# A change to a kernel

A Trainium2 kernel in Tile. Each change is traced through the code before it is run; then its result is given, and at the end why.

## The reference

~~~python
import numpy as np
def setup_inputs():
    batch, seq_len, hidden_dim = 8, 1024, 1024
    intermediate_dim = 4 * hidden_dim
    return {
        "x": np.random.randn(batch, seq_len, hidden_dim).astype(np.float32),
        "w1": np.random.randn(hidden_dim, intermediate_dim).astype(np.float32),
        "w2": np.random.randn(intermediate_dim, hidden_dim).astype(np.float32),
    }
def reference(x: np.ndarray, w1: np.ndarray, w2: np.ndarray) -> np.ndarray:
    h = x @ w1
    h = 0.5 * h * (1 + np.tanh(np.sqrt(2 / np.pi) * (h + 0.044715 * h ** 3)))
    return (h @ w2).astype(np.float32)
import numpy as _np_drawn
_drawn = setup_inputs
def setup_inputs():
    _np_drawn.random.seed(129880786)
    return _drawn()
~~~

## The kernel

This version passes the check below.

~~~python
from contextlib import ExitStack
import concourse.bass as bass
import concourse.tile as tile
from concourse import bass_utils, mybir
from concourse.masks import make_identity
from concourse._compat import with_exitstack
F32 = mybir.dt.float32
DT = mybir.dt.float16
GT = mybir.dt.float16
GELU = mybir.ActivationFunctionType.Gelu_apprx_tanh
ADD = mybir.AluOpType.add
SUB = mybir.AluOpType.subtract
P = 128
B_TERMS = {
    1: ("11", SUB, "22"),
    2: ("11", None, None),
    3: ("12", ADD, "22"),
    4: ("21", ADD, "11"),
    5: ("22", None, None),
    6: ("11", ADD, "12"),
    7: ("21", ADD, "22"),
}
A_TERMS = {
    1: ("11", "22"),
    2: ("21", "22"),
    3: ("11", None),
    4: ("22", None),
    5: ("12", "11"),
    6: ("21", "11"),
    7: ("12", "22"),
}
SUMS = (4, 1, 3, 7, 6)
PLAIN = (2, 5)
BLOCKS = ("21", "11", "22", "12")
MADE_INNER = (6, 7)
FROM_2 = (2,)
IN_M1 = ({}, {2: (5, 0), 8: (5, 1)}, {0: (1, 0), 2: (1, 1), 4: (3, 0), 6: (3, 1)})
INNER = MADE_INNER + FROM_2 + (1, 3, 5)
IN_PLACE = (6, 7)
ORDER = (4, 5, 1, 2, 3, 7, 6)
FILL = (
    {(3, 2): 1, (3, 3): 2, (6, 0): 2, (6, 1): 1, (6, 2): 2, (6, 3): 2},
    {(7, 2): 1, (7, 3): 1, (3, 0): 1, (3, 1): 1, (3, 2): 1, (3, 3): 2, (6, 0): 1, (6, 1): 1, (6, 2): 2, (6, 3): 2},
)
W_TERMS = {1: "11", 2: "21", 3: "22"}
W_SUMS = {1: (5, "12", SUB, "11"), 2: (6, "22", SUB, 1), 3: (7, "22", SUB, "12"), 4: (4, "21", SUB, 2)}
S_TERMS = {1: "11", 2: "12", 4: "22"}
S_SUMS = {1: (5, "21", ADD, "22"), 2: (6, 1, SUB, "11"), 3: (7, "11", SUB, "21"), 4: (3, "12", SUB, 2)}
EARLY = ((1, "11"), (1, "21"), (2, "11"), (2, "21"), (6, "11"), (6, "21"))
W_ORDER = (1, 2, 6, 5, 7, 3, 4)
def slots(table):
    return {(int(k[0]), int(k[1])): v.split() for k, v in (row.split(":") for row in table.split(";"))}
FILL_2 = slots("""00:x122 x112 a11 a12 a13 a14 x222 x212 x622 x612 x621 x611
    ;11:x522;13:a21;14:a22;15:a23;16:a24;17:x521
    ;21:u0 u1;23:a31 u2;24:a32;25:a33;26:a34;27:u3 x511
    ;31:x512;32:d11;33:a51;34:a52;35:a53;36:a54;37:d22 d21 d12
    ;51:e11 e22;53:a61 e21;54:a62;55:a63;56:a64;57:e12 x721
    ;61:x722 x711;62:x712 m11;63:a71;64:a72;65:a73 m22;66:a74;67:m21 m12
    ;71:f11 f12;72:f21 f22;73:n5;74:n1;75:n2;76:n7;77:n6""".replace("\n    ", ""))
@with_exitstack
def kernel_body(
    ctx: ExitStack,
    tc: tile.TileContext,
    x: bass.AP,
    w1: bass.AP,
    w2: bass.AP,
    out: bass.AP,
):
    nc = tc.nc
    x2 = x.flatten_outer_dims()
    out2 = out.flatten_outer_dims()
    T, H = x2.shape
    _, I = w1.shape
    _, O = w2.shape
    SB = 1024
    HT = SB // 2
    NSB = T // SB
    KH = H // P // 2
    NI = I // P // 2
    OH = O // 2
    NQ = HT // P
    QC = 4
    QW = QC * P
    HALF = QC * OH // 2
    up = ctx.enter_context(tc.tile_pool(name="up", bufs=26))
    gp = ctx.enter_context(tc.tile_pool(name="gp", bufs=1))
    gcp = ctx.enter_context(tc.tile_pool(name="gcp", bufs=4))
    tp = ctx.enter_context(tc.tile_pool(name="tp", bufs=10))
    consts = ctx.enter_context(tc.tile_pool(name="consts", bufs=1))
    dram = ctx.enter_context(tc.tile_pool(name="dram", bufs=1, space=bass.MemoryType.DRAM))
    xdram = ctx.enter_context(tc.tile_pool(name="xdram", bufs=2, space=bass.MemoryType.DRAM))
    pp = ctx.enter_context(tc.tile_pool(name="pp", bufs=8, space=bass.MemoryType.PSUM))
    w1v = w1.rearrange("(k p) (b i) -> b p k i", p=P, b=2)
    w2v = w2.rearrange("(a c p) (b o) -> b a p c o", a=2, p=P, b=2)
    w1_d = [dram.tile([P, 7, KH * QW], DT, name=f"w1_d{q}") for q in range(NI // QC)]
    raw_d = [dram.tile([P, 4, KH * QW], DT, name=f"raw_d{q}") for q in range(NI // QC)]
    in_d = {m: dram.tile([P, 4, NI // 2, OH // 2], DT, name=f"in_d{m}") for m in INNER}
    w2_d = [dram.tile([P, 7, QC * OH], DT, name=f"w2_d{q}") for q in range(NI // QC)]
    raw2_d = [dram.tile([P, 4, QC * OH], DT, name=f"raw2_d{q}") for q in range(NI // QC)]
    def psum():
        return pp.tile([P, HT], F32, name="ps")
    def temp():
        return tp.tile([P, HT], F32, name="tmp")
    def unit(rows, cols):
        return up.tile([P, rows, cols], DT, name="u")
    def tt(out, in0, in1, op, pin=False):
        i = nc.vector.tensor_tensor(out=out, in0=in0, in1=in1, op=op)
        if pin:
            tc.keep_in_program_order(i)
    def chunks(t):
        return t.rearrange("p o (c n) -> p o c n", c=QC)
    def flat(t):
        return t.rearrange("p a b -> p (a b)")
    def load_in_order(out, in_, **kw):
        return tc.keep_in_program_order(nc.sync.dma_start(out=out, in_=in_, **kw))
    def act_copy(out, in_):
        tc.keep_in_program_order(nc.scalar.copy(out=out, in_=in_))
    def pool_copy(out, in_):
        pool_last[0] = nc.gpsimd.tensor_copy(out=out, in_=in_)
    pool_last = [None]
    def columns(t, c, n=1):
        h, c = divmod(c, 2)
        return t[:, h * KH:(h + 1) * KH, c * P:(c + n) * P]
    gelu_last = [None]
    def cast_in(dst, src, cast, staged=False, view=lambda st: st):
        if staged:
            st = up.tile([P] + list(src.shape[1:]), F32, name="u")
        else:
            st = gcp.tile([P] + list(src.shape[1:]), F32, name="gc")
        load_in_order(st, src)
        cast(out=dst, in_=view(st))
    class MadeQuad:
        def __init__(self, q, first, store):
            self.q, self.first, self.store, self.ops = q, first, store, {}
            self.raw = {f"{a}{b}": unit(2 * KH, 2 * P) for b in (1, 2) for a in (2, 1)}
            for m in PLAIN:
                self.ops[m] = self.raw[B_TERMS[m][0]]
            if not first:
                for b, t in self.raw.items():
                    nc.sync.dma_start(out=flat(t), in_=raw_d[q][:, BLOCKS.index(b), :])
        def load(self):
            for b, t in self.raw.items():
                k0 = (int(b[0]) - 1) * KH
                halves = t.rearrange("p (h k) n -> p k h n", h=2)
                for k in range(0, KH, 2):
                    cast_in(
                        halves[:, k:k + 2],
                        w1v[int(b[1]) - 1, :, k0 + k:k0 + k + 2, self.q * QW:(self.q + 1) * QW],
                        nc.scalar.copy if k else pool_copy,
                        view=lambda st: st.rearrange("p k (h n) -> p k h n", h=2),
                    )
        def load_cols(self, c, n):
            cs = slice(c * P, (c + n) * P)
            kn = 2 * KH // n
            for b in range(2):
                cast = pool_copy if b and c else nc.scalar.copy
                for k in range(2 * KH - kn, -1, -kn):
                    st = gcp.tile([P, kn, n * P], F32, name="gc")
                    load_in_order(st, w1v[b, :, k:k + kn, cs])
                    for a in range(k // KH, (k + kn) // KH):
                        cast(
                            out=columns(self.raw[f"{a + 1}{b + 1}"], c, n),
                            in_=st[:, a * KH - k:(a + 1) * KH - k, :],
                        )
            return c, n
        def sum(self, m, cols=None, pin=False):
            u, op, v = B_TERMS[m]
            if m not in self.ops:
                self.ops[m] = unit(2 * KH, 2 * P)
            out, in0, in1 = (
                t if cols is None else columns(t, *cols)
                for t in (self.ops[m], self.raw[u], self.raw[v])
            )
            tt(out, in0, in1, op, pin or not self.first)
            if self.store:
                self.stored = nc.gpsimd.dma_start(out=w1_d[self.q][:, m - 1, :], in_=flat(self.ops[m]))
        def chunk(self, m, c):
            return columns(self.ops[m], c % QC)
        def keep_raw(self):
            for b, t in self.raw.items():
                load_in_order(raw_d[self.q][:, BLOCKS.index(b), :], flat(t))
    def stored(d, raw, m):
        return raw[:, BLOCKS.index(B_TERMS[m][0]), :] if m in PLAIN else d[:, m - 1, :]
    class StoredHalf:
        def __init__(self, i):
            q, h = divmod(i, 2)
            self.ops = {}
            n = KH * 2 * P
            for k, m in enumerate(ORDER):
                if k % 2 == 0:
                    two = up.tile([P, 2, KH, 2 * P], DT, name="u")
                self.ops[m] = two[:, k % 2]
                nc.sync.dma_start(
                    out=self.ops[m].rearrange("p k n -> p (k n)"),
                    in_=stored(w1_d[q], raw_d[q], m)[:, h * n:(h + 1) * n],
                )
        def chunk(self, m, c):
            return self.ops[m][:, :, c % 2 * P:(c % 2 + 1) * P]
    def load_pieces(m):
        pieces = []
        for q in range(NI // QC):
            pieces.append(unit(2, HALF))
            nc.sync.dma_start(out=flat(pieces[q]), in_=stored(w2_d[q], raw2_d[q], m))
        return pieces
    class XOps(dict):
        def __init__(self, blocks):
            self.blocks = blocks
            self[3], self[4] = blocks["11"], blocks["22"]
        def make(self, *ms, cols=slice(None), pin=False, over=False):
            for m in ms:
                u, v = A_TERMS[m]
                if m not in self:
                    self[m] = self.blocks[u] if over and m in IN_PLACE else unit(KH, HT)
                tt(self[m][:, :, cols], self.blocks[u][:, :, cols], self.blocks[v][:, :, cols], SUB, pin)
    def x_blocks():
        return {b: unit(KH, HT) for b in ("22", "21", "12", "11")}
    def keep_clock(bank, n):
        for _ in range(n):
            tc.keep_in_program_order(
                nc.tensor.matmul(bank, lhsT=idle[:, :P], rhs=idle, start=True, stop=True)
            )
    def x_first():
        identity = consts.tile([P, P], F32, name="identity")
        make_identity(nc, identity)
        idle_bank = psum()
        keep_clock(idle_bank, 7)
        blocks = x_blocks()
        xs = XOps(blocks)
        for a in (1, 0):
            for q in range(NQ):
                r0 = a * HT + q * P
                xn = up.tile([P, 2, HT], F32, name="u")
                load_in_order(flat(xn), x2[r0:r0 + P, :])
                for k in (1, 0):
                    ps = psum()
                    for j in range(KH):
                        nc.tensor.matmul(
                            ps[:, j * P:(j + 1) * P],
                            lhsT=xn[:, k, j * P:(j + 1) * P],
                            rhs=identity,
                            is_transpose=True,
                            start=(j == 0),
                            stop=(j == KH - 1),
                        )
                    nc.scalar.copy(
                        out=blocks[f"{a + 1}{k + 1}"][:, :, q * P:(q + 1) * P],
                        in_=ps.rearrange("p (j t) -> p j t", t=P),
                    )
                keep_clock(idle_bank, 2 if a else (1, 1, 1, 12)[q])
                if a == 0 and q == 1:
                    xs.make(5, 1, 7, 6, cols=slice(0, HT // 2))
            if a:
                xs.make(2)
        return xs
    def x_cast(s, after, rows=range(0, SB, P), xb=None):
        if xb is None:
            xb = xdram.tile([SB, H], DT, name="xb")
        with tc.issue_after(after.ins):
            for q in rows:
                nc.gpsimd.dma_start(out=xb[q:q + P, :], in_=x2[s * SB + q:s * SB + q + P, :])
        return xb
    def x_cast_paced(s, g_chunk, q, xb):
        mark = nc.gpsimd.tensor_copy(out=pace, in_=g_chunk[:, :2])
        return x_cast(s, mark, range(q * P, (q + 2) * P, P), xb)
    def x_transpose(xb, dma, blocks=None, which=range(4)):
        blocks = blocks or x_blocks()
        for b, t in [list(blocks.items())[i] for i in which]:
            a, k = int(b[0]) - 1, int(b[1]) - 1
            for j in range(KH):
                dma(
                    t[:, j, :],
                    xb[a * HT:(a + 1) * HT, (k * KH + j) * P:(k * KH + j + 1) * P],
                    transpose=True,
                )
        return blocks
    def matmul1(xs, sb, quads):
        g = {b: gp.tile([P, NI, HT], GT, name=f"g{b}") for b in ("11", "12", "21", "22")}
        def product(bank, w, m, first, last):
            source, c = w
            ops = source.chunk(m, c)
            for k in range(KH):
                nc.tensor.matmul(
                    bank,
                    lhsT=ops[:, k, :],
                    rhs=xs[m][:, k, :],
                    start=(first and k == 0),
                    stop=(k == KH - 1),
                    skip_group_check=not first,
                )
        def gelu(b, c, src):
            gelu_last[0] = nc.scalar.activation(out=g[b][:, c, :], in_=src, func=GELU)
        late = None
        def finish(c, w, q, s2):
            product(q, w, 6, False, True)
            c22 = temp()
            tt(c22, q, s2, ADD)
            gelu("22", c, c22)
        more, splits = [], []
        xb = [None]
        early = {1: {}, 2: {}, 6: {}}
        blocks = None
        def ahead(q, step):
            if q == NI // QC:
                return
            if step == 0:
                quad = MadeQuad(q, sb == 0, sb == 1)
                quads.append(quad)
                if sb == 0:
                    quad.load()
                    quads[q - 1].keep_raw()
            for m in ((), (4,), (1, 3), (7, 6))[step]:
                quads[q].sum(m)
        if sb == 0:
            quads.append(MadeQuad(0, True, False))
            rest = slice(HT // 2, HT)
            xs.make(5, cols=rest)
            cs = quads[0].load_cols(0, 1)
            quads[0].sum(4, cs)
            for m in (1, 3, 7, 6):
                if m != 3:
                    xs.make(m, cols=rest)
                quads[0].sum(m, cs)
            for c, n in ((1, 1), (2, 2)):
                more.append(quads[0].load_cols(c, n))
        for c in range(NI):
            q, j = divmod(c, QC)
            if sb > 1:
                if c % 2 == 0:
                    quads += [StoredHalf(i) for i in range(len(quads), min(c // 2 + 3, NI // 2))]
                w = quads[c // 2], c
            else:
                if j == 0:
                    ahead(q + 1, 0)
                w = quads[q], c
            pb, qb = psum(), psum()
            product(pb, w, 4, True, False)
            v = temp()
            nc.scalar.copy(out=v, in_=pb)
            product(qb, w, 5, True, False)
            u = temp()
            tt(u, v, qb, SUB)
            if late is not None:
                finish(*late)
            rb = psum()
            product(rb, w, 1, True, False)
            s = temp()
            tt(s, u, rb, ADD)
            if sb == 0 and c < 2:
                for m in SUMS:
                    quads[0].sum(m, more[c], True)
            product(pb, w, 2, False, True)
            gelu("21", c, pb)
            s2 = temp()
            tt(s2, s, pb, SUB)
            product(qb, w, 3, False, False)
            gelu("12", c, qb)
            product(rb, w, 7, False, True)
            c11 = temp()
            tt(c11, u, rb, ADD)
            gelu("11", c, c11)
            late = (c, w, qb, s2)
            if sb < 2 and j:
                ahead(q + 1, j)
            if sb < 3:
                if c in IN_M1[sb]:
                    splits += split_in_m1(*IN_M1[sb][c])
                while splits and sb == 2:
                    splits.pop(0)()
                if c in (5, 6, 7, 8, 11, 12, 13, 14) and sb == 1:
                    splits.pop(0)()
            if 1 < sb < NSB - 1:
                if c in (1, 3, 5, 7):
                    xb[0] = x_cast_paced(sb + 1, g["12"][:, c, :], c - 1, xb[0])
                if c == 9:
                    blocks = x_blocks()
                if c > 8 and c % 2:
                    x_transpose(xb[0], load_in_order, blocks, range((c - 9) // 2, (c - 7) // 2))
            if sb > 1 and c >= NI - len(EARLY):
                m, b = EARLY[c - NI + len(EARLY)]
                gu, gv = (inner_block(g[t], b) for t in A_TERMS[m])
                early[m][b] = gu if m in IN_PLACE else unit(NI // 2, HT // 2)
                nc.gpsimd.tensor_tensor(out=early[m][b], in0=gu, in1=gv, op=SUB)
        finish(*late)
        return g, early, None if blocks is None else XOps(blocks)
    def store(sb, b, q, src, **kw):
        r0 = sb * SB + (int(b[0]) - 1) * HT + q * P
        o0 = (int(b[1]) - 1) * OH
        return nc.gpsimd.dma_start(out=out2[r0:r0 + P, o0:o0 + OH], in_=src, **kw)
    def store_quarter(sb, o, b, src):
        r0 = sb * SB + (int(o[0]) - 1) * HT + (int(b[0]) - 1) * HT // 2
        o0 = (int(o[1]) - 1) * OH + (int(b[1]) - 1) * OH // 2
        rows = out2[r0:r0 + HT // 2, o0:o0 + OH // 2].rearrange("(i p) n -> p i n", p=P)
        return nc.sync.dma_start(out=rows, in_=src)
    def store_rows(sb, o, a, src, **kw):
        r0 = sb * SB + (int(o[0]) - 1) * HT + a * HT // 2
        o0 = (int(o[1]) - 1) * OH
        rows = out2[r0:r0 + HT // 2, o0:o0 + OH].rearrange("(i p) n -> p i n", p=P)
        return nc.gpsimd.dma_start(out=rows, in_=src, **kw)
    def matmul2_made(sb, g, keep_w1, xb):
        raw = {b: [] for b in BLOCKS}
        sums = {}
        def late_copy(out, in_):
            with tc.issue_after(gelu_last[0].ins):
                nc.scalar.copy(out=out, in_=in_)
        def bring(bs, cast, staged):
            for q in range(NI // QC):
                for b in bs:
                    t = unit(2, HALF)
                    raw[b].append(t)
                    if sb:
                        load_in_order(flat(t), raw2_d[q][:, BLOCKS.index(b), :])
                        continue
                    for j in range(0, QC, 2):
                        c = q * QC + j
                        cast_in(
                            chunks(t)[:, :, j:j + 2, :],
                            w2v[int(b[1]) - 1, int(b[0]) - 1, :, c:c + 2, :],
                            cast,
                            staged,
                            view=lambda st: st.rearrange("p c (o n) -> p o c n", o=2),
                        )
                if q == 0 and keep_w1 is not None and "11" in bs:
                    keep_w1()
        def keep(bs):
            if sb == 0:
                for b in bs:
                    for q in range(NI // QC):
                        load_in_order(raw2_d[q][:, BLOCKS.index(b), :], flat(raw[b][q]))
        def start(m, over=None):
            sums[m] = raw[over] if over else [unit(2, HALF) for _ in range(NI // QC)]
        def add(m, q):
            u, op, v = B_TERMS[m]
            t = sums[m][q]
            tt(t, raw[u][q], raw[v][q], op, m != 4)
            if sb:
                n = HALF if m in MADE_INNER and q < 2 else 2 * HALF
                nc.gpsimd.dma_start(out=w2_d[q][:, m - 1, :n], in_=flat(t)[:, :n])
        def pieces(m):
            return raw[B_TERMS[m][0]] if m in PLAIN else sums[m]
        def copy_out(b, q, ps):
            c = temp()
            nc.scalar.copy(out=c, in_=ps)
            return store(sb, b, q, c), c
        u, c21, at = {}, {}, {}
        d = halves()[1]
        pb, qb, rb = [], [], []
        bring(("11", "21"), pool_copy, False)
        start(4)
        for q in range(NI // QC):
            add(4, q)
        def out21(q):
            at[q], c21[q] = copy_out("21", q, pb[q])
        def minus5(q):
            tt(u[q], u[q], qb[q], SUB, True)
            tt(d[q], u[q], c21[q], SUB, True)
        def plus1(q):
            tt(d[q], d[q], rb[q], ADD, True)
        def out11(q):
            tt(u[q], u[q], rb[q], ADD, True)
            store(sb, "11", q, u[q])
        def out12(q):
            copy_out("12", q, qb[q])
        def out22(q):
            tt(d[q], d[q], qb[q], ADD, True)
            at["last"] = store(sb, "22", q, d[q])
        steps = []
        for m, banks, first, sum_m, over, post in (
            (2, pb, False, None, None, out21),
            (5, qb, True, 1, None, minus5),
            (1, rb, True, 7, "21", plus1),
            (7, rb, False, 3, "22", out11),
            (3, qb, False, 6, "11", out12),
            (6, qb, False, None, None, out22),
        ):
            steps += [(m, q, banks, first, sum_m, over, post) for q in range(NQ)]
        ops = {}
        def prepare(i):
            if i >= len(steps):
                return
            m, q, banks, first, sum_m, over, _ = steps[i]
            if sum_m is not None:
                if q == 0:
                    start(sum_m, over)
                add(sum_m, q)
            ops[i] = operand2(g, m, q, True)
        fill = [lambda m=m: xs.make(m, pin=True, over=True) for m in (5, 1, 2, 7, 6)]
        if sb:
            fill = split_jobs(7, lambda: sums[7]) + fill + split_jobs(6, lambda: sums[6])
        else:
            fill += [lambda m=m: quad.sum(m) for m in SUMS]
        for i in range(2):
            prepare(i)
        if sb:
            for m in FROM_2:
                for job in split_jobs(m, lambda: pieces(m)):
                    job()
        for q, ps in product2(g, 4, pieces(4), pb, True, True):
            u[q] = temp()
            nc.vector.tensor_copy(out=u[q], in_=ps)
        bring(("22",), late_copy, True)
        bring(("12",), late_copy, True)
        keep(("21", "22", "11", "12"))
        for i, (m, q, banks, first, _, _, post) in enumerate(steps):
            prepare(i + 2)
            if first:
                banks.append(psum())
            matmuls2(banks[q], ops[i], pieces(m), first)
            post(q)
            if (m, q) == (2, 1) and sb == 0:
                xb = x_cast(sb + 1, at[1])
            if (m, q) == (5, NQ - 1):
                xs = XOps(x_transpose(xb, load_in_order))
            if (m, q) == (3, 1) and sb == 0:
                quad = MadeQuad(0, False, True)
            if (m, q) == (6, 0) and sb:
                quad = StoredHalf(0)
            for _ in range(FILL[sb].get((m, q), 0)):
                fill.pop(0)()
        while fill:
            fill.pop(0)()
        return xs, [quad]
    def split_jobs(m, pieces):
        t = {}
        def operand(v, h):
            if isinstance(v, int):
                return t[v][:, h * QC:(h + 1) * QC, :]
            k, b = int(v[0]) - 1, int(v[1]) - 1
            return chunks(pieces()[2 * k + h])[:, b]
        def make(n):
            _, u, op, v = W_SUMS[n]
            t[n] = unit(NI // 2, OH // 2)
            for h in range(2):
                tt(t[n][:, h * QC:(h + 1) * QC, :], operand(u, h), operand(v, h), op, True)
            nc.gpsimd.dma_start(out=in_d[m][:, n - 1], in_=t[n])
        return [lambda n=n: make(n) for n in W_SUMS]
    def split_in_m1(m, h):
        raw, t = [], {}
        pool, name = (gcp, "gc") if m == 5 else (up, "u")
        for k in range(2):
            raw.append(pool.tile([P, 2, HALF], DT, name=name))
            q = 2 * k + h
            nc.sync.dma_start(out=flat(raw[k]), in_=stored(w2_d[q], raw2_d[q], m))
        def make(n):
            _, u, op, v = W_SUMS[n]
            if n % 2:
                t["two"] = pool.tile([P, 2, HALF], DT, name=name)
            t[n] = t["two"][:, (n + 1) % 2]
            in0, in1 = (
                t[b] if isinstance(b, int) else raw[int(b[0]) - 1][:, int(b[1]) - 1] for b in (u, v)
            )
            if m == 5:
                tt(t[n], in0, in1, op, True)
            else:
                nc.gpsimd.tensor_tensor(out=t[n], in0=in0, in1=in1, op=op)
            nc.gpsimd.dma_start(
                out=in_d[m][:, n - 1, h * QC:(h + 1) * QC, :].rearrange("p c n -> p (c n)"), in_=t[n]
            )
        return [lambda n=n: make(n) for n in W_SUMS]
    def inner_block(t, b):
        a, k = int(b[0]) - 1, int(b[1]) - 1
        return t[:, k * NI // 2:(k + 1) * NI // 2, a * HT // 2:(a + 1) * HT // 2]
    def quarter(acc, b):
        a, o = int(b[0]) - 1, int(b[1]) - 1
        return acc[a][:, :, o * OH // 2:(o + 1) * OH // 2]
    def pair(t):
        return t.rearrange("p (i n) -> p i n", i=2)
    class Inner:
        def __init__(self, m, g, rows=lambda a, t: None, part=lambda b, t: None, base=None, x=()):
            self.m, self.rows, self.part, self.base = m, rows, part, base
            self.u, self.v = (None if b is None else g[b] for b in A_TERMS[m])
            self.x, self.s, self.y = dict(x), {}, {}
            if self.v is None:
                self.x = {b: inner_block(self.u, b) for b in BLOCKS}
        def load(self):
            for j in W_ORDER:
                self.y[j] = unit(NI // 2, OH // 2)
                if j not in W_TERMS:
                    n = next(n for n in W_SUMS if W_SUMS[n][0] == j)
                    nc.sync.dma_start(out=self.y[j], in_=in_d[self.m][:, n - 1])
                else:
                    self.load_raw(j)
        def load_raw(self, j):
            k, b = (int(d) - 1 for d in W_TERMS[j])
            for h in range(2):
                d = stored(w2_d[2 * k + h], raw2_d[2 * k + h], self.m)
                nc.sync.dma_start(
                    out=self.y[j][:, h * QC:(h + 1) * QC, :].rearrange("p c n -> p (c n)"),
                    in_=d[:, b * HALF:(b + 1) * HALF],
                )
        def make_x(self, b):
            self.x[b] = inner_block(self.u, b) if self.m in IN_PLACE else unit(NI // 2, HT // 2)
            tt(self.x[b], inner_block(self.u, b), inner_block(self.v, b), SUB, True)
        def make(self, n):
            j, u, op, v = S_SUMS[n]
            self.s[n] = gcp.tile([P, NI // 2, HT // 2], GT, name="gc")
            in0, in1 = (self.s[t] if isinstance(t, int) else self.x[t] for t in (u, v))
            tt(self.s[n], in0, in1, op, True)
        def multiply(self, j, bank, first):
            t = self.x[S_TERMS[j]] if j in S_TERMS else next(
                self.s[n] for n in S_SUMS if S_SUMS[n][0] == j
            )
            for i in range(2):
                for c in range(NI // 2):
                    tc.keep_in_program_order(nc.tensor.matmul(
                        bank[:, i * OH // 2:(i + 1) * OH // 2],
                        lhsT=t[:, c, i * P:(i + 1) * P],
                        rhs=self.y[j][:, c, :],
                        start=(first and i == 0 and c == 0),
                        stop=(c == NI // 2 - 1),
                        skip_group_check=not first or i > 0,
                    ))
        def steps(self, into):
            a, b, c = psum(), psum(), psum()
            for n, (j, bank, first, out, adds) in enumerate((
                (1, a, True, "11", ()),
                (2, b, True, None, ("11",)),
                (6, a, False, "12", ()),
                (5, c, True, None, ("12",)),
                (7, a, False, "22", (("22", c),)),
                (3, b, True, None, ("12",)),
                (4, a, False, "21", ()),
            ), 1):
                self.multiply(j, bank, first)
                if out is not None:
                    t = quarter(into, out)
                    if self.base is None:
                        act_copy(t, pair(bank))
                    else:
                        tt(t, quarter(self.base, out), pair(bank), ADD, True)
                for o in adds:
                    o, ps = o if isinstance(o, tuple) else (o, bank)
                    t = quarter(into, o)
                    tt(t, t, pair(ps), ADD, True)
                for o, at in (("11", 2), ("22", 5), ("12", 6), ("21", 7)):
                    if n == at:
                        self.part(o, quarter(into, o))
                if n > 5:
                    self.rows(n - 6, into[n - 6])
                yield n
    def operand2(g, m, q, pin=False):
        u, v = A_TERMS[m]
        cols = slice(q * P, (q + 1) * P)
        if v is None:
            return g[u][:, :, cols]
        a = gcp.tile([P, NI, P], GT, name="gc")
        tt(a, g[u][:, :, cols], g[v][:, :, cols], SUB, pin)
        return a
    def matmuls2(bank, a, pieces, first, cs=range(NI), pin=False):
        for c in cs:
            i = nc.tensor.matmul(
                pair(bank),
                lhsT=a[:, c, :],
                rhs=chunks(pieces[c // QC])[:, :, c % QC, :],
                start=(first and c == 0),
                stop=(c == NI - 1),
                skip_group_check=not first,
            )
            if pin:
                tc.keep_in_program_order(i)
    def product2(g, m, pieces, banks, first, by_chunk=False):
        if first:
            banks.extend(psum() for _ in range(NQ))
        if by_chunk:
            for c0 in range(0, NI, QC):
                for q in range(NQ):
                    matmuls2(banks[q], operand2(g, m, q), pieces, first, range(c0, c0 + QC))
                    if c0 + QC == NI:
                        yield q, banks[q]
            return
        for q in range(NQ):
            matmuls2(banks[q], operand2(g, m, q), pieces, first)
            yield q, banks[q]
    def half():
        return up.tile([P, 2, OH], F32, name="u")
    def halves():
        tiles = [half(), half()]
        return tiles, [tiles[q // 2][:, q % 2, :] for q in range(NQ)]
    def matmul2(sb, g, early, nxt):
        end = sb == NSB - 1
        u2, u = halves()
        into = {}
        def out(o, **kw):
            return lambda a, t: store_rows(sb, o, a, t, **kw)
        products = {
            1: Inner(1, g, x=early[1]),
            2: Inner(2, g, out("21", accum_op=ADD), x=early[2]),
            3: Inner(3, g),
            5: Inner(5, g),
            6: Inner(6, g, out("22", accum_op=ADD), x=early[6]),
        }
        if end:
            products[7] = Inner(7, g, part=lambda b, t: store_quarter(sb, "11", b, t), base=u2)
        else:
            products[7] = Inner(7, g, out("11", accum_op=ADD))
        def post4(q, ps):
            act_copy(u[q], ps)
            store(sb, "21", q, u[q])
        def add(o, m, b, op):
            t = quarter(o, b)
            tt(t, t, quarter(into[m], b), op, True)
        def run(key):
            for job in FILL_2.get(key, ()):
                kind, b = job[0], job[1:]
                m, i, a = int(b[0]), b[1:], int(b[0]) - 1
                if kind == "x" and i not in products[m].x:
                    products[m].make_x(i)
                elif kind == "a":
                    products[m].make(int(i))
                elif kind == "u":
                    tt(u[m], u[m], into[1][m // 2][:, m % 2, :], ADD, True)
                elif kind == "d":
                    add(into[1], 2, b, SUB)
                elif kind == "e":
                    add(into[1], 3, b, ADD)
                    if b in ("21", "12"):
                        store_rows(sb, "22", a, into[1][a])
                elif kind == "m":
                    add(u2, 5, b, SUB)
                    if b in ("21", "12") and not end:
                        store_rows(sb, "11", a, u2[a])
                elif kind == "f":
                    add(into[3], 5, b, ADD)
                    if b in ("22", "12"):
                        store_rows(sb, "12", a, into[3][a])
                elif kind == "n" and nxt is not None:
                    nxt.make(m, pin=True, over=True)
        def claim():
            t = half()
            act_copy(t[:, 0, :1], warm)
            return t
        order = (4, 1, 2, 3, 5, 6, 7)
        pieces = load_pieces(4)
        run((0, 0))
        for m, after in zip(order, order[1:] + (None,)):
            if m in products:
                into[m] = [claim(), claim()]
            if after is not None:
                products[after].load()
            if m in products:
                for n in products[m].steps(into[m]):
                    run((m, n))
                continue
            for q in range(NQ):
                ps = psum()
                matmuls2(ps, operand2(g, m, q), pieces, True, pin=True)
                post4(q, ps)
    idle = consts.tile([P, HT], DT, name="idle")
    nc.vector.memset(idle, 0.0)
    warm = consts.tile([P, 1], F32, name="warm")
    pace = consts.tile([P, 2], DT, name="pace")
    nc.vector.memset(warm, 0.0)
    nc.scalar.activation(out=warm, in_=warm, func=GELU)
    xs, quads = x_first(), []
    for sb in range(NSB):
        g, early, nxt = matmul1(xs, sb, quads)
        if sb < 2:
            xb = x_cast(sb + 1, quads[2].stored) if sb else None
            xs, quads = matmul2_made(sb, g, None if sb else quads[-1].keep_raw, xb)
            continue
        matmul2(sb, g, early, nxt)
        if nxt is not None:
            xs, quads = nxt, [StoredHalf(0)]
_INS = ['x', 'w1', 'w2']
_OUTS = [((8, 1024, 1024), 'float32')]
def kernel(**inputs):
    import numpy as _np
    import concourse.bacc as _bacc
    import concourse.tile as _tile
    from concourse import mybir as _mybir
    from concourse.bass_utils import run_bass_kernel_spmd as _run
    nc = _bacc.Bacc("TRN2", target_bir_lowering=False, num_devices=1)
    arrays, args = {}, []
    for name in _INS:
        a = _np.ascontiguousarray(inputs[name])
        if a.dtype.kind in "iu":
            a = a.astype(_np.int64)
        arrays[f"in_{name}_dram"] = a
        args.append(nc.dram_tensor(f"in_{name}_dram", a.shape, _mybir.dt.from_np(a.dtype), kind="ExternalInput").ap())
    for i, (shape, dtype) in enumerate(_OUTS):
        dt = _mybir.dt.from_np(_np.dtype(dtype))
        args.append(nc.dram_tensor(f"out_{i}_dram", shape, dt, kind="ExternalOutput").ap())
    with _tile.TileContext(nc) as tc:
        kernel_body(tc, *args)
    r = _run(nc, [arrays], core_ids=[0])
    got = tuple(r.results[0][f"out_{i}_dram"] for i in range(len(_OUTS)))
    return got[0]
~~~

## The check

Each version is built for the chip and then run in the instruction-level simulator with its race detector on. The run must end, and the outputs must be finite and agree with the reference within bounds. A version can fail by a data race, a semaphore race, a deadlock, NaN or inf, wrong values, a read of memory that it has not written, or a refusal by the build. The simulator fills memory that was never written with NaN and refuses most reads of bytes that still belong to an earlier tile. Tile gives a tile its slot at its first write; tiles of one tag take their slots in the order in which the code first writes them, while other ready work may be reordered; a deadlock over slots is found when the kernel is built.

## Change 1, to the kernel above

~~~diff
--- before.py
+++ after.py
@@ -33,9 +33,9 @@
 PLAIN = (2, 5)
 BLOCKS = ("21", "11", "22", "12")
 MADE_INNER = (6, 7)
-FROM_2 = (2,)
-IN_M1 = ({}, {2: (5, 0), 8: (5, 1)}, {0: (1, 0), 2: (1, 1), 4: (3, 0), 6: (3, 1)})
-INNER = MADE_INNER + FROM_2 + (1, 3, 5)
+FROM_2 = (4,)
+IN_M1 = ({}, {1: (5, 0), 4: (5, 1), 7: (2, 0), 10: (2, 1)}, {0: (1, 0), 2: (1, 1), 4: (3, 0), 6: (3, 1)})
+INNER = (1, 2, 3, 4, 5, 6, 7)
 IN_PLACE = (6, 7)
 ORDER = (4, 5, 1, 2, 3, 7, 6)
 FILL = (
@@ -50,12 +50,13 @@
 W_ORDER = (1, 2, 6, 5, 7, 3, 4)
 def slots(table):
     return {(int(k[0]), int(k[1])): v.split() for k, v in (row.split(":") for row in table.split(";"))}
-FILL_2 = slots("""00:x122 x112 a11 a12 a13 a14 x222 x212 x622 x612 x621 x611
-    ;11:x522;13:a21;14:a22;15:a23;16:a24;17:x521
-    ;21:u0 u1;23:a31 u2;24:a32;25:a33;26:a34;27:u3 x511
-    ;31:x512;32:d11;33:a51;34:a52;35:a53;36:a54;37:d22 d21 d12
-    ;51:e11 e22;53:a61 e21;54:a62;55:a63;56:a64;57:e12 x721
-    ;61:x722 x711;62:x712 m11;63:a71;64:a72;65:a73 m22;66:a74;67:m21 m12
+FILL_2 = slots("""00:a41 a42 x122 x112
+    ;42:a44;43:a11;44:a12;45:a13;46:a14;47:x222
+    ;11:x212;13:a21;14:a22;15:a23;16:a24;17:x622
+    ;21:u11 u12;22:x612;23:a31 u21;24:a32;25:a33;26:a34;27:u22 x522
+    ;31:x521 x511;32:x512;33:a51;34:a52;35:a53;36:a54;37:d11 d22
+    ;51:d21 d12;52:e11;53:a61 e22;54:a62 e21;55:a63;56:a64 e12;57:x721
+    ;61:x722;62:x711;63:a71 x712;64:a72;65:a73 m11;66:a74 m22;67:m21 m12
     ;71:f11 f12;72:f21 f22;73:n5;74:n1;75:n2;76:n7;77:n6""".replace("\n    ", ""))
 @with_exitstack
 def kernel_body(
@@ -196,12 +197,6 @@
                 )
         def chunk(self, m, c):
             return self.ops[m][:, :, c % 2 * P:(c % 2 + 1) * P]
-    def load_pieces(m):
-        pieces = []
-        for q in range(NI // QC):
-            pieces.append(unit(2, HALF))
-            nc.sync.dma_start(out=flat(pieces[q]), in_=stored(w2_d[q], raw2_d[q], m))
-        return pieces
     class XOps(dict):
         def __init__(self, blocks):
             self.blocks = blocks
@@ -354,6 +349,8 @@
             tt(s2, s, pb, SUB)
             product(qb, w, 3, False, False)
             gelu("12", c, qb)
+            if c == NI - 1:
+                finish(c, w, qb, s2)
             product(rb, w, 7, False, True)
             c11 = temp()
             tt(c11, u, rb, ADD)
@@ -366,7 +363,7 @@
                     splits += split_in_m1(*IN_M1[sb][c])
                 while splits and sb == 2:
                     splits.pop(0)()
-                if c in (5, 6, 7, 8, 11, 12, 13, 14) and sb == 1:
+                for _ in range(2 if sb == 1 and c > 2 and c % 3 < 2 and splits else 0):
                     splits.pop(0)()
             if 1 < sb < NSB - 1:
                 if c in (1, 3, 5, 7):
@@ -380,7 +377,10 @@
                 gu, gv = (inner_block(g[t], b) for t in A_TERMS[m])
                 early[m][b] = gu if m in IN_PLACE else unit(NI // 2, HT // 2)
                 nc.gpsimd.tensor_tensor(out=early[m][b], in0=gu, in1=gv, op=SUB)
-        finish(*late)
+            if sb > 1 and c == NI - 2:
+                early[4] = gcp.tile([P, NI // 2, HT // 2], GT, name="gc")
+                u, v = (inner_block(g["22"], b) for b in ("11", "21"))
+                nc.gpsimd.tensor_tensor(out=early[4], in0=u, in1=v, op=SUB)
         return g, early, None if blocks is None else XOps(blocks)
     def store(sb, b, q, src, **kw):
         r0 = sb * SB + (int(b[0]) - 1) * HT + q * P
@@ -535,7 +535,7 @@
         return [lambda n=n: make(n) for n in W_SUMS]
     def split_in_m1(m, h):
         raw, t = [], {}
-        pool, name = (gcp, "gc") if m == 5 else (up, "u")
+        pool, name = (gcp, "gc") if m in (2, 5) else (up, "u")
         for k in range(2):
             raw.append(pool.tile([P, 2, HALF], DT, name=name))
             q = 2 * k + h
@@ -548,7 +548,7 @@
             in0, in1 = (
                 t[b] if isinstance(b, int) else raw[int(b[0]) - 1][:, int(b[1]) - 1] for b in (u, v)
             )
-            if m == 5:
+            if m in (2, 5):
                 tt(t[n], in0, in1, op, True)
             else:
                 nc.gpsimd.tensor_tensor(out=t[n], in0=in0, in1=in1, op=op)
@@ -677,24 +677,22 @@
         return tiles, [tiles[q // 2][:, q % 2, :] for q in range(NQ)]
     def matmul2(sb, g, early, nxt):
         end = sb == NSB - 1
-        u2, u = halves()
         into = {}
         def out(o, **kw):
             return lambda a, t: store_rows(sb, o, a, t, **kw)
         products = {
+            4: Inner(4, g, out("21")),
             1: Inner(1, g, x=early[1]),
             2: Inner(2, g, out("21", accum_op=ADD), x=early[2]),
             3: Inner(3, g),
             5: Inner(5, g),
             6: Inner(6, g, out("22", accum_op=ADD), x=early[6]),
         }
+        products[4].s[3] = early[4]
         if end:
-            products[7] = Inner(7, g, part=lambda b, t: store_quarter(sb, "11", b, t), base=u2)
+            products[7] = Inner(7, g, part=lambda b, t: store_quarter(sb, "11", b, t))
         else:
             products[7] = Inner(7, g, out("11", accum_op=ADD))
-        def post4(q, ps):
-            act_copy(u[q], ps)
-            store(sb, "21", q, u[q])
         def add(o, m, b, op):
             t = quarter(o, b)
             tt(t, t, quarter(into[m], b), op, True)
@@ -707,7 +705,7 @@
                 elif kind == "a":
                     products[m].make(int(i))
                 elif kind == "u":
-                    tt(u[m], u[m], into[1][m // 2][:, m % 2, :], ADD, True)
+                    add(into[4], 1, b, ADD)
                 elif kind == "d":
                     add(into[1], 2, b, SUB)
                 elif kind == "e":
@@ -715,9 +713,9 @@
                     if b in ("21", "12"):
                         store_rows(sb, "22", a, into[1][a])
                 elif kind == "m":
-                    add(u2, 5, b, SUB)
+                    add(into[4], 5, b, SUB)
                     if b in ("21", "12") and not end:
-                        store_rows(sb, "11", a, u2[a])
+                        store_rows(sb, "11", a, into[4][a])
                 elif kind == "f":
                     add(into[3], 5, b, ADD)
                     if b in ("22", "12"):
@@ -729,21 +727,16 @@
             act_copy(t[:, 0, :1], warm)
             return t
         order = (4, 1, 2, 3, 5, 6, 7)
-        pieces = load_pieces(4)
+        products[4].load()
         run((0, 0))
         for m, after in zip(order, order[1:] + (None,)):
-            if m in products:
-                into[m] = [claim(), claim()]
+            into[m] = [claim(), claim()]
             if after is not None:
                 products[after].load()
-            if m in products:
-                for n in products[m].steps(into[m]):
-                    run((m, n))
-                continue
-            for q in range(NQ):
-                ps = psum()
-                matmuls2(ps, operand2(g, m, q), pieces, True, pin=True)
-                post4(q, ps)
+            if m == 7 and end:
+                products[7].base = into[4]
+            for n in products[m].steps(into[m]):
+                run((m, n))
     idle = consts.tile([P, HT], DT, name="idle")
     nc.vector.memset(idle, 0.0)
     warm = consts.tile([P, 1], F32, name="warm")
~~~

### Trace

1. The hunks in order.
- Constants: `FROM_2 = (4,)`; `IN_M1[1]` becomes `{1: (5, 0), 4: (5, 1), 7: (2, 0), 10: (2, 1)}`; `INNER` covers 1 to 7, so `in_d[4]` exists.
- `FILL_2`: new job slots, adding a41, a42, a44 and the four-block `u` jobs.
- `load_pieces` is removed.
- `matmul1`: `finish` for c=15 moves before product 7 of that chunk. The pops in sb 1 become two at a time. `early[4]`, a "gc" tile, is written by GpSimd at c=14.
- `split_in_m1`: m=2 now uses pool `gcp`, tag "gc", and the Vector engine.
- `matmul2`: product 4 becomes an `Inner`. `into[4]` (tag "u") replaces `u` and `u2`, and `base` is set late.

2. Sizes. H=1024 gives KH=4, I=4096 gives NI=16, OH=512, QC=4, HALF=1024. A "gc" tile of `split_in_m1` is 2·1024·2 = 4096 bytes. `early[4]` is 8·256·2 = 4096 bytes. Existing "gc" staging tiles are also 4096 bytes, for example `[P, 2, 512]` in F32, so no slot grows.
Do all the "gc" tiles share slots? Per partition, `up` is 26·4096 = 106496, `gp` is 4·16384 = 65536, `gcp` is 4·4096 = 16384 and `tp` is 10·2048 = 20480: 208896 in total. The constants `identity` (512), `idle` (1024), `warm` and `pace` add under 2 KiB. The Trainium skill's SBUF page gives about 208 KiB (212992 bytes) usable. A second set of four slots in `gcp` would not fit, and one tag "gc" with four slots serves every tile named so.

3. The moved `finish`. At c=15 the call at the top finishes c=14. After `gelu("12", c, qb)`, product 6 accumulates into the same `qb`, and `c22 = q + s2` has the operands it had before. `s2` is written just above by `tt(s2, s, pb, SUB)`. The `late` set afterwards is never used, and c=15 is finished exactly once. This closes.

4. `early[4]`. At c=14 it subtracts blocks "11" and "21" of `g["22"]`; both have k=0, so chunks 0 to 7. Chunk 7 is written by the `finish` issued in c=8. Does it match `S_SUMS[3] = (7, "11", SUB, "21")`? It does, and `products[4].s[3] = early[4]` files it under the key that `multiply(7)` looks up. Both inputs and the output are in SBUF, so GpSimd may run the instruction. Closed.

5. Weights of product 4 in DRAM. `load` reads `in_d[4]`, written by `split_jobs` in sb 1 through `FROM_2`, and `stored(w2_d, ..., 4)`. In `add`, 4 is not in `MADE_INNER`, so n is `2 * HALF` and all its bytes are written. For m=2, `split_in_m1` in sb 1 reads `raw2_d` block "11", written by `keep` in sb 0. Every byte has a writer.

6. Values in `matmul2`. `into[4]` is stored to "21" by `rows` at steps 6 and 7, then `u11 u12` at (2,1), `u21` at (2,3) and `u22` at (2,7) add M1. The first `d` job, which changes `into[1]`, is at (3,7), after all of these. `e22`, `e21` precede the row 1 store and `e11`, `e12` the row 0 store. The `m` jobs run at 65 to 67, after product 5. In-place x6 blocks follow their x2 blocks (x222 at 47, x622 at 17; x212 at 11, x612 at 22). x721 to x712 follow the last x5 block at 32. The values are consistent.

7. "gc" in `matmul2`. `early[4]`, s1, s2 and s4 of product 4 fill the four slots. a11 at (4,3) comes after `multiply(6)`, the last reader of s2; a12 follows the use of s1, a13 that of s3 and a14 that of s4. Closed.

8. "u" in `matmul2`. Before product 4 the live tiles can be 4 (nxt) + 4 (early) + 7 (y of 4) + 2 (x122, x112) + 2 (`into[4]`) + 7 (y of 1) = 26, which equals `bufs=26`. At (1,1), x212 may wait after the y tiles of product 2; PE step 2 of product 1 frees a y and x112 without needing that Vector instruction. No cycle there.

9. Pops in sb 1. `2 if sb == 1 and c > 2 and c % 3 < 2 and splits` acts at c = 3, 4, 6, 7, 9, 10, 12, 13. Four splits give 16 jobs and eight trips pop 16, so none is left over.

10. "gc" slots across those trips. One split makes two raw tiles at once, by `raw.append(pool.tile(...))` and `nc.sync.dma_start(out=flat(raw[k]), ...)`. Jobs n=1 and n=3 each first write a new tile, by `if n % 2: t["two"] = pool.tile(...)`.
- c=1: split (5,0) writes R0 and R1. Two slots are held.
- c=3: jobs 1 and 2. Job 1 first writes tile A; job 2 fills its other half. Three slots are held.
- c=4: `splits += split_in_m1(*IN_M1[sb][c])` stands before the pops, so split (5,1) first emits the loads of S0 and S1. S0 takes the fourth slot and S1 needs a fifth. Only then are jobs 3 and 4 of the first split popped, and job 3 needs a new tile B.

11. Could R0, R1 or A be released before S1? `W_SUMS[3] = (7, "22", SUB, "12")` reads R1 and R0. `W_SUMS[4] = (4, "21", SUB, 2)` reads R1 and `t[2]`, which lies in A. Thus R0 lives until job 3, and R1 and A until job 4. S0 lives until the jobs of the second split, which come later still.
Could job 3 take its slot ahead of S1? Tiles of one tag are first written in code order, and B follows S1 in that order. S1 waits for a release, the earliest release needs job 3, and job 3 needs B, which waits behind S1. That is a closed cycle.

12. Did the earlier schedule have it? It loaded the second split at c=8, when jobs 1 to 3 had been popped at 5, 6 and 7. R0 was free by then, and the remaining job 4 reused the existing B, so it could run and free R1 for S1. The new trip at c=4 leaves job 3, which needs a tile, behind the loads. The same overlap stands at c=7 and c=10.

13. Does another consumer release "gc" here? In sb 1 `MadeQuad` loads from `raw_d` without `gcp`, `early` is for sb > 1, and the `operand2` tiles of sb 0 are finished. None can supply a slot to S1.

14. Weighing. The new arithmetic, the DRAM writers and the "u" slots close. The "gc" cycle at sb=1, c=4 does not depend on timing: four slots hold R0, R1, A and S0, S1 cannot be placed, and job 3 stands behind it. The forecast is a deadlock over slots, found when the kernel is built.

Verdict before the run: it deadlocks (chance of passing: 5 in 100).

### Result

The version deadlocked.

~~~text
DeadlockException: Deadlock detected!
Tile gc_2262 (needed by I-2263, InstDMACopy from kernel.py::542) is waiting for a slot of tag 'gc' (without tag= or offset=, a tile's tag is its name) of pool 'gcp' (bufs=4); all of that tag's slots are held by gc_2090, gc_2092, gc_2200, gc_2260.
If the tiles on a line above must be live at the same time, raise bufs= for their tag or give some of them another tag.
  line 775, in kernel: with _tile.TileContext(nc) as tc:
~~~

## Trying a fix

Steps 10 to 12 found it. Line 542 is the raw load in `split_in_m1`: by allocation order gc_2090 and gc_2092 are R0 and R1, gc_2200 is A, gc_2260 is S0, and waiting gc_2262 is S1. Each split's loads must follow the previous split's four jobs, also at 7 and 10.

~~~diff
--- before.py
+++ after.py
@@ -35,5 +35,5 @@
 MADE_INNER = (6, 7)
 FROM_2 = (4,)
-IN_M1 = ({}, {1: (5, 0), 4: (5, 1), 7: (2, 0), 10: (2, 1)}, {0: (1, 0), 2: (1, 1), 4: (3, 0), 6: (3, 1)})
+IN_M1 = ({}, {1: (5, 0), 5: (5, 1), 8: (2, 0), 11: (2, 1)}, {0: (1, 0), 2: (1, 1), 4: (3, 0), 6: (3, 1)})
 INNER = (1, 2, 3, 4, 5, 6, 7)
 IN_PLACE = (6, 7)
~~~

Loads at 1, 5, 8 and 11 each follow the pops at 3 and 4, 6 and 7, 9 and 10; the last jobs run at 12 and 13. All 16 jobs still run, and every old tile can be released without a new one. Space is unchanged. What remains is the untested `matmul2`: exactly 26 "u" tiles before product 4, Vector waits at (1, 1) and (3, 1) that later PE steps should release, and rounding in the new inner product. A pass is likelier than not. Chance of passing: 83 in 100.

The patched version passed the check.

The patched version passed, so the build finds no slot deadlock and the values hold; it was not run on a chip. The patch cures the fault and gives up only the earlier place of three splits' loads in the code. "Each split's loads must follow the previous split's four jobs" is too strong: following job 3 suffices, as the original load at c=8 shows. By the code, placing the pops in sb 1 before the loads would mend it too; that was not run. The other hunks passed only together.

## Why change 1 failed

Tiles of one tag are first written in the order in which the code writes them. So a job that gives a slot back cannot first write a new tile of that tag while an earlier tile still waits. The kernel before the change was protected because the second split's loads at c=8 came after job 3, the last job of a split that needs a new tile; job 4 needs none.

On a chip. The build stops while the instructions are being ordered, so no program exists and nothing reaches a chip.

The trace in hindsight. Steps 10 and 11 decided it, and both hold: they count the four held slots, and job 3 behind the waiting load.

Recounted: the pool sum of 208896 bytes, the 16 pops over eight trips, the 26 "u" tiles of step 8, and the earlier kernel's pops at 5, 6 and 7 before its load at c=8. Step 12's same overlap at c=7 and c=10 follows from the code, but the failing build stopped before reaching it; the patch moves the loads of those two splits as well. The patched version keeps the other hunks, so for this check its pass settles the doubts on space, on the early `finish`, on `early[4]` and on the "u" slots, though not for each hunk alone.

To carry over. When a change moves loads or the jobs that consume them within one tag, count the live tiles at each load. Where a load has to wait for a slot, check that some job can give one back without first needing a new tile of that tag that comes after the load in code order.
